# A change to a kernel

A Trainium2 kernel in raw Bass. Each change is traced through the code before it is run; then its result is given, and at the end why.

## The inputs

From the reference program:

~~~python
D_MODEL = 1024
BATCH = 1
SEQ = 512
DEPTH = 1
MOBA_HEADS = 8
MOBA_HEAD_DIM = 64
MOBA_BLOCK = 256
MOBA_TOPK = 3
MOBA_Q_CHUNK = 16
MOBA_WIDTH = MOBA_HEADS * MOBA_HEAD_DIM
DIFF_HEADS = 4
DIFF_HEAD_DIM = 64
DIFF_Q_BLOCK = 128
DIFF_WIDTH = DIFF_HEADS * 2 * DIFF_HEAD_DIM
N_BRANCHES = 2
IN_COLS = 3 * MOBA_WIDTH + 3 * DIFF_WIDTH + N_BRANCHES * D_MODEL
D_FF = -(-8 * D_MODEL // (3 * 256)) * 256
NORM_EPS = 1e-6
SUBLN_EPS = 1e-5
ALIBI_MAX_BIAS = 8.0
NEG = -1e30
CHUNK = 64
N_MEM = 256
MEM_HEADS = 4
MEM_HEAD_DIM = D_MODEL // MEM_HEADS
MIX_WIDTH = D_MODEL
HG_WIDTH = MIX_WIDTH // 2
HG_HEADS = 4
HG_HEAD_DIM = HG_WIDTH // HG_HEADS
SB_WIDTH = MIX_WIDTH - HG_WIDTH
SB_HEADS = 8
SB_HEAD_DIM = SB_WIDTH // SB_HEADS
SB_BLOCK = 128
D_FF_2 = 2816
IN_COLS_2 = 4 * HG_WIDTH + 3 * SB_WIDTH
EPS = 1e-6
_drawn_inputs = setup_inputs
def setup_inputs(seed=0):
    out = dict(first_inputs(seed))
    for name, value in second_inputs(seed + 1).items():
        if name != "x":
            out[name + "_2"] = value
    return out
def setup_inputs(seed=0):
    import zlib
    import numpy as np
    out = dict(_drawn_inputs(seed))
    spreads = {}
    factors = {'lam_q1': 8.0,
     'ffn1_norm_2': 8.0,
     'mix_norm_2': 4.5,
     'hg_gnorm_2': 8.0,
     'sb_gnorm_2': 46.897,
     'mem_q_norm_2': 8.0,
     'mem_kv_norm_2': 8.0,
     'ffn2_norm_2': 25.719}
    for name, (base, spread) in spreads.items():
        noise = np.random.default_rng([zlib.crc32(name.encode()), seed]).standard_normal(out[name].shape)
        drawn = base * np.exp(spread * noise) if base else spread * noise
        out[name] = __import__('jax').numpy.asarray(drawn.astype(out[name].dtype))
    for name, factor in factors.items():
        out[name] = (out[name] * factor).astype(out[name].dtype)
    return out
~~~

## The kernel

This version passes the check below. Parts that the changes do not touch are left out, as marked.

~~~python
import math
from contextlib import ExitStack
import numpy as np
import concourse.bass as bass
from concourse import mybir
F32 = mybir.dt.float32
F32R = mybir.dt.float32r
U32 = mybir.dt.uint32
ALU = mybir.AluOpType
ACT = mybir.ActivationFunctionType
AX = mybir.AxisListType
P = 128
T = 512
D = 1024
KD = D // P
# ... lines 16 to 18 left out
NRAW = 4
NSPL = 3
NTILE = 23
LEVELS = (64, 32, 16, 8, 4, 2, 1)
# ... lines 23 to 32 left out
PARTS = ((3, 2), (1, 0))
# ... lines 34 to 38 left out
COL, ROWS = {}, 0
for _name, _n in GAINS:
    COL[_name] = ROWS
# ... lines 42 to 51 left out
    def inc(self, name, key=None, by=1):
        n = self.count[name] = self.count.get(name, 0) + by
        if key is not None:
            self.value[name, key] = n
        return self.handle.get(name), by
    def at(self, name, key):
        return self.handle.get(name), self.value.get((name, key), 0)
# ... lines 59 to 62 left out
        self.engine, self.passed = engine, {}
    def wait_ge(self, sem, value):
        if sem is not None and self.passed.get(sem.name, 0) < value:
            self.passed[sem.name] = value
            self.engine.wait_ge(sem, value)
class Blank:
    def wait_ge(self, *a, **k):
        return self
# ... lines 71 to 74 left out
class Ring:
    def __init__(self, items):
        self.free = [(i, ()) for i in items]
        self.slot, self.after = {}, {}
    def take(self, key):
        self.slot[key], self.after[key] = self.free.pop(0)
    def give(self, key, *after):
        assert all(i != self.slot[key] for i, _ in self.free)
        self.free.append((self.slot[key], after))
# ... lines 84 to 87 left out
class Plan:
    def __init__(self, total):
        self.total = total
# ... lines 91 to 97 stand in the diff
    def dma(self):
        self.step("weight_dma", self.n_dma)
        self.n_dma += 1
    def split_to(self, n):
# ... lines 102 to 116 stand in the diff
            self.step("mm", len(self.groups) - 1, k)
        if ahead:
            self.split_to(n + cnt + NSPL)
        return [("mm", n + i) for i in range(cnt)]
    def bank(self, key):
        self.banks.take(key)
        return key
    def square(self, acc, c, src, cols, ev):
# ... lines 125 to 135 left out
    def feed(self, gen, c, gcol, free):
        key = ("n", gen)
        self.step("feed", gen, c, gcol + c, free)
        if gen in SUMMED:
# ... lines 140 to 148 left out
    def rstd(self, key, acc, ev, ones, eps, cols=T):
# ... lines 150 to 152 left out
        self.tiles.take(("R", key))
# ... lines 154 to 157 left out
    def norm(self, gen):
        if gen not in self.held:
            self.held[gen] = True
            self.rstd(("n", gen), None if gen in SUMMED else ("n", gen), ("acc_last", ("n", gen)), "onesD", 0)
        return ("n", gen)
# ... lines 163 to 174 stand in the diff
        return [self.normed(gen, p[0], b, mm, *p[3:]) for p, b, mm in zip(ps, banks, mms)]
    def turn(self, src, ev, dst, n):
        self.bank(("tb", dst))
# ... lines 178 to 182 left out
    def split_tile(self, src, ev, buf, gen, n):
        self.step("split_tile", src, ev, buf, gen, n, self.gfree if buf == "G" else self.hfree)
    def scores(self, u, i, q, k):
        slope = [DIFF_S[u - 4]] * 2 if u >= 4 else MOBA_S[2 * u:2 * u + 2]
        free = [self.held.get(("L", half), ()) for half in range(2)]
        for half in range(2):
            self.bank(("sc", (u, half), i))
        self.step("scores", u, i, slope, q, k, free)
        for half in range(2):
            self.banks.give(("sc", (u, half), i), ("lg", ((u, half), i)))
    def turn_probs(self, u, name, parts, ev, lo=LO):
        bank = self.bank(("tp", u, name))
        free = [e for _, _, PT in parts for e in self.held.get(("PT", PT), ())]
# ... lines 196 to 205 left out
        for half in range(2):
            self.tiles.take(("bias", (u, half)))
        self.scores(u, 3, q, k)
        self.scores(u, 2, q, k)
        for half in range(2):
            self.step("peak", (u, half), half, 0)
        yield
        for half in range(2):
# ... lines 214 to 219 left out
        for half in range(2):
            self.tiles.give(("bias", (u, half)), ("lg", ((u, half), 0)))
        for half in range(2):
            self.step("peak", (u, half), half, 1)
        yield "first"
        for half in range(2):
            self.step("exps", (u, half), half, 1)
        for part in range(2):
# ... lines 228 to 233 left out
        bank = ("ub", u)
# ... lines 235 to 269 left out
        self.tiles.give(("R", key), ("y", key))
# ... lines 271 to 273 left out
        def step():
            for r in sorted(running, key=lambda r: {"first": 0, None: 1, "last": 2}[r[1]]):
                r[1] = next(r[0], running)
            running[:] = [r for r in running if r[1] is not running]
# ... lines 278 to 290 left out
    def ffn(self, gen, gate, g0, up, u0, down, evac, third0):
        R = None
        for n, (f0, nf) in enumerate(THIRDS):
            G = third0 + n
            for f in range(nf):
# ... lines 296 to 299 left out
                if n == f == 0 and gen in SUMMED:
                    sums = iter(range(-1, KD))
                    def before():
# ... lines 303 to 305 left out
                    mg, mu = self.mtiles([sg, su], ("H", gen, 0), [bg, bu], before=before)
                    before()
                elif n == f == 0:
                    mg, mu = self.mtiles([sg, su], ("H", gen, 0), [bg, bu])
                else:
                    mg, = self.mtiles([sg], ("H", gen, 0), [bg])
                t, go = self.normed(gen, ("gt", key), bg, mg, 1.0, "Silu")
                R = self.norm(gen)
                self.step("gate_r", key, go, R)
                if not n == f == 0:
                    mu, = self.mtiles([su], ("H", gen, 0), [bu])
                self.step("gate_up", key, mu, bu)
                self.banks.give(bu, ("gu", key))
                self.split_tile(("gt", key), ("gu", key), "G", G, f)
                self.tiles.give(("gt", key), ("xl", ("G", G, f)))
# ... lines 321 to 327 stand in the diff
                mm, = self.mtiles([(down, f0, nf, mt * P)], ("G", G, 0), [b])
                evac(n, mt, b, mm)
            self.gfree = (mm,)
    def post_norm(self, gen, outs, acc, acc_ev, gcol, nextcol, heads):
        cols = [u * 256 + d * P for u in heads for d in range(2)]
        made = [self.memory_mtile(cols[0])]
        self.rstd(("post", gen), acc, acc_ev, "onesD", 0)
        free = self.hfree
# ... lines 336 to 343 left out
        self.tiles.give(("R", ("post", gen)), ("post", (gen, KD - 1)))
        for i, u in enumerate(heads):
            self.memory_pair(("mk", u), made[2 * i:2 * i + 2])
    def memory_mtile(self, c0, ahead=True):
        b = self.bank(("mb", c0))
        mm, = self.mtiles([("mem_w_kv_2", 0, KD, c0)], ("M", 0, 0), [b], 256, ahead=ahead)
# ... lines 350 to 352 left out
        for d, (b, mm) in enumerate(made):
            self.step("memory_pair", key, d, b, mm)
            self.banks.give(b, ("mp", (key, d)))
    def add_x(self, gen, scale, nextcol):
        free = self.hfree
        def evac(mt, b, mm, part=0, last=True):
            before = ("x", (gen, mt, part - 1)) if part else ("x", (gen - 1, mt))
            self.step("add_x", gen, mt, b, mm, scale, before, None if last else part)
            self.banks.give(b, ("x", (gen, mt)) if last else ("x", (gen, mt, part)))
            if last:
                self.feed(gen, mt, nextcol, free)
        return evac
    def half_ffn(self, gen, gu, down, nextcol, third0):
        evac = []
        def down_evac(n, mt, b, mm):
            if not evac:
# ... lines 369 to 375 stand in the diff
        rest = list(rest)
        def before():
            fn = rest.pop(0) if rest else None
            if fn is not None:
                fn()
        for first, n in GROUPS:
            banks = [self.bank(("ob", gen, mt)) for mt in range(first, first + n)]
            mms = self.mtiles([(name, 0, KD, mt * P) for mt in range(first, first + n)], ("G", G, 0), banks, before=before)
            for i, mm in enumerate(mms):
                evac(first + i, banks[i], mm)
        self.gfree = (mm,)
# ... lines 387 to 421 left out
        self.tiles.give(("R", "mem"), ("mr", 0))
    def first_block(self, turn):
# ... lines 424 to 434 left out
        mem = self.memory_in()
# ... lines 436 to 447 left out
            def project(i):
                if u == 0 and i == 2:
                    gate(*early[0])
                    return None
                if u == 0 and i == 0:
                    return self.hgroup(0, ps[0:2], lambda: next(turn, None))
                if u == 0:
                    more_consts()
                    return self.hgroup(0, ps[2:3])
                if u == 4 and i == 2:
                    more_small()
                if (ORDER.index(u), i) in MEM_AT:
                    next(mem, None)
                return self.hgroup(0, [ps[i]])
            return [lambda i=i: project(i) for i in range(3)], lambda done: self.softmax_unit(u, *done)
        self.pipeline([unit(u) for u in ORDER], [lambda g=g: gate(*g) and None for g in early[1:]])
        for _ in mem:
# ... lines 465 to 469 left out
            self.split_tile(key, ev, "H", "m", c)
            self.tiles.give(key, ("xl", ("H", "m", c)))
            ready.append(c)
        merged = []
        for mt in range(KD):
# ... lines 475 to 482 left out
                mm, = self.mtiles([(name, 0, 4, mt * P)], ("G", 0, 4 * br), [b])
# ... lines 484 to 494 left out
        self.gfree = (mm,)
        outs = []
        for first, n in GROUPS:
# ... lines 498 to 506 left out
        self.hfree = (mm,)
        self.post_norm(1, outs, "oacc1", ev, COL["norm_mix_post_g"], COL["norm_ffn_pre_g"], (0, 1))
        outs, state = [], []
        def evac(third, mt, b, mm):
            key = ("o", 2, mt)
            if third == 0:
                self.tiles.take(key)
            self.step("down", key, third, b, mm)
            ev = ("dn", (mt, third))
            self.banks.give(b, ev)
            if third == 2:
                outs.append((key, ev))
                state.append(self.square("oacc2", mt, key, T, ev))
# ... lines 520 to 522 left out
        free = [self.held.get(("L", half), ()) for half in range(2)]
# ... lines 524 to 528 left out
    def stick_unit(self, u, q, k, vr):
        self.stick_part(u, 0, q, k)
        v = self.turn(*vr, ("tv", u), 4)
        yield
        self.step("stick_exp", u, 0)
# ... lines 534 to 551 stand in the diff
        self.tiles.give(v[0], mm)
        ev = self.square(key, 0, bank, T, mm)
# ... lines 554 to 558 left out
    def prepare(self, u, n, q, f):
# ... lines 560 to 599 left out
        kt = self.turn(("kd", u), ("kd", u), ("kt", u), 3)
# ... lines 601 to 608 left out
        bank = self.bank(("gub", u))
        mm = ("go", u)
# ... lines 611 to 622 left out
        self.tiles.give(g, ("og", u))
# ... lines 624 to 626 left out
        free = self.held.get(("L", u % 2), ())
# ... lines 628 to 651 left out
    def second_block(self):
        self.half_ffn(2, "ffn1_w_gu_2", "ffn1_w_down_2", COL["mix_norm_2"], 4)
        self.out_gate = [None] * 4
# ... lines 655 to 672 stand in the diff
                self.mem_v[u] = (("mv", u), ("mp", (("mv", u), 1)))
# ... lines 674 to 680 stand in the diff
            def project(d):
                if u < 3 and d == 1:
                    turned(u)
                if u == 3 and d == 0:
                    half(3, 0)
                return self.hgroup(4, [(("mqr", u, d), "mem_w_q_2", u * 256 + d * P, 0.0625)])
            return [lambda d=d: project(d) for d in range(2)], lambda done: self.memory_unit(u, *done)
        step = self.pipeline([memory(u) for u in range(4)], [lambda: half(3, 1)], True)
# ... lines 689 to 727 stand in the diff
    def run(self):
        self.step("first_consts")
        self.tiles.take("gain0")
        self.bank("gain0")
        self.step("gain0")
        self.tiles.give("gain0", ("g0", 0))
# ... lines 734 to 743 left out
        turn = self.turns()
        for _ in range(EARLY):
            next(turn)
# ... lines 747 to 752 stand in the diff
    def tile(self, key):
        return self.mem["TS"][:, self.plan.tiles.slot[key], :]
    def bank(self, key):
        return self.mem["PS"][self.plan.banks.slot[key]]
# ... lines 757 to 764 left out
    def tile_free(self, key):
        return self.plan.tiles.after[key]
    def bank_free(self, key):
        return self.plan.banks.after[key]
    def x_hi(self, xs, k, cols):
# ... lines 770 to 775 stand in the diff
    return slice(PO[j], PO[j] + P * (4 - j))
def turned(m, bk, parts):
# ... lines 778 to 785 left out
    i, half = b
    c, n = {3: (SLO[3], T), 2: (SLO[0], T), 1: (SLO[1], 256)}[i]
    return m["L"][half][:, c:c + n - cut], bk[:, 0:n - cut]
def tensor_program(e, sg, plan, m):
    g, at = Gate(e), Homes(plan, m)
    ident = m["ident"]
    def wait_all(events):
        for ev in events:
            g.wait_ge(*sg.at(*ev))
    def gain0():
        bk = at.bank("gain0")
        g.wait_ge(*sg.at("ident", 0))
        g.wait_ge(*sg.at("d_first", 0))
        e.transpose(bk[:, 0:KD], at.tile("gain0")[0:KD, 0:P], ident[0:KD, 0:KD]).then_inc(*sg.inc("g0", 0))
# ... lines 800 to 808 left out
        bk, f = at.bank(("tx", c)), (c % 2) * P
# ... lines 810 to 815 left out
    def memory_turn(c):
        v = at.tile(("ml", c)).rearrange("p (i f) -> p i f", i=2)
        bk = at.bank(("mt", c))
        g.wait_ge(*sg.at(f"d_mem{c}", c))
        wait_all(at.bank_free(("mt", c)))
        for a in range(2):
            for j in range(2):
# ... lines 823 to 834 stand in the diff
            g.wait_ge(*sg.at("xh", (xs[0], xs[1], xs[2] + k)))
            e.matmul(bk, wh, xh, start=k == 0, stop=False)
            g.wait_ge(*sg.at("lo", n + i))
            e.matmul(bk, wl, xh, start=False, stop=False)
# ... lines 839 to 845 stand in the diff
        if c == 0:
            wait_all(at.bank_free(("stat", key)))
        e.matmul(at.bank(("stat", key)), m["onesD"], at.tile((key, c)), start=c == 0, stop=c == KD - 1).then_inc(
            *(sg.inc("ssq", (key, c)) if c < KD - 1 else sg.inc("stat", key)))
    def rstd(key, acc, ev, ones, eps, cols):
        if acc is None:
            return
        bk = at.bank(("stat", key))
        g.wait_ge(*sg.at(*(("ones", 0) if ones == "onesD" else ("const", 0))))
# ... lines 855 to 857 left out
    def turn(src, ev, dst, n):
        bk, t = at.bank(("tb", dst)), at.tile(src)
# ... lines 860 to 868 left out
        for half in range(2):
# ... lines 870 to 874 left out
        bk, c = at.bank(("tp", u, name)), 0
        g.wait_ge(*sg.at(*ev))
        wait_all(at.bank_free(("tp", u, name)))
        for half, j, _ in parts:
# ... lines 879 to 913 left out
        H, E, bk = LEVELS[n], at.tile(("E", u, n)), at.bank(("lv", u, n))
# ... lines 915 to 923 left out
        bk, F, Q = at.bank(("dg", u)), at.tile(f[0]), at.tile(q[0])
# ... lines 925 to 932 left out
        bk, K, V = at.bank(("kv", u)), at.tile(kt[0]), at.tile(v[0])
# ... lines 934 to 941 left out
        bk, V, St, B, At = at.bank(("gub", u)), at.tile(v[0]), at.tile(("St", u)), at.tile(("B", u)), m["AT"][:, u % 2, :]
# ... lines 943 to 953 left out
        bk, kv = at.bank(("ms", u, p)), at.tile(("mk", u))
# ... lines 955 to 964 left out
    def memory_probs(u, j, free):
        bk, L = at.bank(("mj", u, j)), m["L"][u % 2]
# ... lines 967 to 971 left out
    def memory_values(u, d, v):
        bk, V, PT = at.bank(("mo", 2 * u + d)), at.tile(v[0]), m["PT"][u % 2]
        g.wait_ge(*sg.at(*v[1]))
        wait_all(at.bank_free(("mo", 2 * u + d)))
        for j in range(2):
            g.wait_ge(*sg.at("mq", (u, j)))
# ... lines 978 to 1006 stand in the diff
def scalar_program(e, sg, plan, m):
    g, at = Gate(e), Homes(plan, m)
    G, S, X = m["G"], m["SM"], m["X"]
    tables = []
    def wait_all(events):
        for ev in events:
            g.wait_ge(*sg.at(*ev))
    def explog():
# ... lines 1015 to 1026 stand in the diff
        wait_all(free)
        e.activation(m["HH"][:, c, :], X[:, c, :], ACT.Copy, scale=G[:, gcol:gcol + 1]).then_inc(*sg.inc("xh", ("H", gen, c)))
    def square(acc, home, src, cols, ev):
        g.wait_ge(*sg.at(*ev))
        wait_all(at.tile_free(home))
        e.activation(at.tile(home)[:, 0:cols], at.view(src)[:, 0:cols], ACT.Square).then_inc(*sg.inc("sq", home))
    def rstd(key, acc, ev, ones, eps, cols):
        bk, r = at.bank(("stat", key))[:, 0:cols], at.tile(("R", key))[:, 0:cols]
        explog()
        g.wait_ge(*sg.at("stat", key))
        g.wait_ge(*sg.at("ones", 0))
        wait_all(at.tile_free(("R", key)))
# ... lines 1039 to 1050 stand in the diff
        e.activation(at.tile(key), at.bank(bank), ACT.Copy).then_inc(*sg.inc("pl", key))
    def turn(src, ev, dst, n):
        g.wait_ge(*sg.at("tn", dst))
        wait_all(at.tile_free(dst))
        e.activation(at.tile(dst)[:, 0:n * P], at.bank(("tb", dst))[:, 0:n * P], ACT.Copy).then_inc(*sg.inc("td", dst))
    def split_tile(src, ev, buf, gen, n, free):
# ... lines 1057 to 1073 left out
        st, L = m["ST"][:, half, :], m["L"][half]
# ... lines 1075 to 1105 left out
        e.activation(v, v, ACT.Exp, scale=-1.0).then_inc(*sg.inc("sw", (u, part)))
# ... lines 1107 to 1111 left out
    def prepare(u, n, q, f):
        E = at.tile(("E", u, n))
# ... lines 1114 to 1116 left out
    def k_decay(u, f):
        E = at.tile(("kd", u))
# ... lines 1119 to 1131 left out
    def memory_scores(u, p, q0, q1, free, tot):
        L, st, bk = m["L"][u % 2], m["ST"][:, u % 2, :], at.bank(("ms", u, p))
# ... lines 1134 to 1136 left out
        for a in range(2):
            i = 2 * p + a
            o = e.activation(L[:, i * 256:(i + 1) * 256], bk[:, a * 256:(a + 1) * 256], ACT.Exp,
                             bias=st[:, 4 + i:5 + i], accum_out=st[:, 8 + i:9 + i])
        o.then_inc(*sg.inc("me", (u, p)))
    def memory_probs(u, j, free):
# ... lines 1143 to 1167 stand in the diff
        if i:
            y = m["O"][h][:, i, a * T:(a + 1) * T]
# ... lines 1170 to 1180 stand in the diff
def vector_program(e, sg, plan, m):
    g, at = Gate(e), Homes(plan, m)
    G, S, X = m["G"], m["SM"], m["X"]
    def wait_all(events):
        for ev in events:
            g.wait_ge(*sg.at(*ev))
    def gain0():
        g.wait_ge(*sg.at("g0", 0))
        e.tensor_copy(G[:, 0:KD], at.bank("gain0")[:, 0:KD]).then_inc(*sg.inc("gain", 0))
# ... lines 1190 to 1192 left out
    def small_terms():
# ... lines 1194 to 1216 left out
        e.reduce_sum(S[:, 25:26], lam[:, 2, :], axis=AX.X).then_inc(*sg.inc("lam", 0))
        g.wait_ge(*sg.at("st_b", 1))
        e.tensor_tensor(S[:, 28:29], S[:, 27:28], S[:, 26:27], ALU.subtract).then_inc(*sg.inc("st_v"))
        g.wait_ge(*sg.last("st_v"))
        e.tensor_scalar(S[:, 29:30], S[:, 28:29], -LAM_INIT, None, ALU.add).then_inc(*sg.inc("small", 0))
    def consts(i):
        if i == 2:
            g.wait_ge(*sg.at("ident", 0))
# ... lines 1225 to 1234 stand in the diff
        e.tensor_copy(X[:, c, :], at.bank(("tx", c))).then_inc(*sg.inc("x", (0, c)))
    def feed(gen, c, gcol, free):
        g.wait_ge(*sg.at("xh", ("H", gen, c)))
        g.wait_ge(*sg.at("x", (gen, c)))
        e.scalar_tensor_tensor(m["HL"][:, c, :], X[:, c, :], G[:, gcol:gcol + 1], m["HH"][:, c, :].bitcast(F32),
                               ALU.mult, ALU.subtract).then_inc(*sg.inc("xl", ("H", gen, c)))
    def square_last(acc, c, cols):
# ... lines 1242 to 1244 left out
        e.tensor_tensor(a, a, s, ALU.add).then_inc(*sg.inc("acc_last", acc))
    def rstd(key, acc, ev, ones, eps, cols):
        bk, R, a = at.bank(("stat", key))[:, 0:cols], at.tile(("R", key))[:, 0:cols], at.tile(("Ra", key))[:, 0:cols]
        g.wait_ge(*sg.at("rs", key))
        wait_all(at.tile_free(("Ra", key)))
        e.scalar_tensor_tensor(a, R, 4.0, R, ALU.mult, ALU.mult).then_inc(*sg.inc("rv"))
        g.wait_ge(*sg.last("rv"))
# ... lines 1252 to 1258 stand in the diff
        e.scalar_tensor_tensor(at.tile(key), at.bank(bank), scale, at.tile(("R", R)), ALU.mult, ALU.mult).then_inc(*sg.inc("pj", key))
    def split_tile(src, ev, buf, gen, n, free):
        g.wait_ge(*sg.at("xh", (buf, gen, n)))
        g.wait_ge(*sg.at(*ev))
        wait_all(free)
        e.tensor_tensor(m[buf + "L"][:, n, :], at.view(src), m[buf + "H"][:, n, :].bitcast(F32), ALU.subtract).then_inc(
# ... lines 1265 to 1282 left out
        for half in range(2):
# ... lines 1284 to 1287 left out
            e.tensor_tensor_reduce(out=m["L"][half][:, rows_of(i)], in0=at.bank(("sc", key, i))[:, 0:n],
                                   in1=at.tile(("bias", key))[:, 384 - i * P:T], scale=1.0, scalar=-3.0e38,
                                   op0=ALU.add, op1=ALU.max, accum_out=m["ST"][:, half, i:i + 1]).then_inc(*sg.inc("lg", (key, i)))
# ... lines 1291 to 1295 left out
        st, L, c = m["ST"][:, half, :], m["L"][half], PARTS[part][-1]
# ... lines 1297 to 1304 left out
        st, L, c = m["ST"][:, half, :], m["L"], PARTS[part][-1]
# ... lines 1306 to 1344 left out
        t, mt = at.tile(key), key[2]
# ... lines 1346 to 1356 left out
        e.scalar_tensor_tensor(y, y, G[:, gcol:gcol + 1], at.tile(("R", ("post", gen))), ALU.mult, ALU.mult).then_inc(
            *sg.inc("post", (gen, c)))
# ... lines 1359 to 1389 left out
    def prepare(u, n, q, f):
        H = LEVELS[n]
        E, K, Q = (blocks(at.tile(x), 2 * H) for x in (("E", u, n), f[0], q[0]))
# ... lines 1393 to 1398 left out
        H = LEVELS[n]
# ... lines 1400 to 1408 left out
    def k_decay(u, f):
        E = at.tile(("kd", u))
# ... lines 1411 to 1423 left out
        bk, St, tot = at.bank(("kv", u)), at.tile(("St", u)), m["ST"][:, u % 2, 0:4]
# ... lines 1425 to 1432 left out
    def out_gate(u, gate, gev):
        y = at.tile(("y", ("g", u)))
        g.wait_ge(*sg.at("y", ("g", u)))
        g.wait_ge(*sg.at(*gev))
        e.tensor_tensor(y, y, at.tile(gate), ALU.mult).then_inc(*sg.inc("og", u))
    def memory_scores(u, p, q0, q1, free, tot):
        st, bk = m["ST"][:, u % 2, :], at.bank(("ms", u, p))
# ... lines 1440 to 1444 left out
    def memory_scaled(u):
        L, st = m["L"][u % 2], m["ST"][:, u % 2, :]
# ... lines 1447 to 1452 left out
        o.then_inc(*sg.inc("mn", u))
    def add_half(key, b, mm):
# ... lines 1455 to 1475 stand in the diff
        if i == 0:
            y = m["O"][h][:, 0, a * T:(a + 1) * T]
            g.wait_ge(*sg.at("fR", h))
            g.wait_ge(*sg.at("oc", (h, KD - 1)))
            e.tensor_scalar(y, y, m["ST"][:, h, 0:1], None, ALU.mult).then_inc(*sg.inc("ov", (h, a)))
    todo = dict(gain0=gain0, gain1=gain1, small_terms=small_terms, consts=consts, split=split, turn_x=turn_x, feed=feed,
                square_last=square_last, rstd=rstd, normed=normed, split_tile=split_tile, memory_lo=memory_lo, memory_r=memory_r,
                memory_pair=memory_pair, scores=scores, peak=peak, scaled=scaled, combine=combine, turn_probs=turn_probs,
# ... lines 1484 to 1490 stand in the diff
def pool_program(e, sg, plan, m):
    g, at = Gate(e), Homes(plan, m)
    def wait_all(events):
        for ev in events:
            g.wait_ge(*sg.at(*ev))
    def fill(ap, value):
        e.memset(ap, value).then_inc(*sg.inc("fill"))
        g.wait_ge(*sg.last("fill"))
# ... lines 1499 to 1558 left out
        e.tensor_tensor(t, t, at.tile(("R", R)), ALU.mult).then_inc(*sg.inc("gr", key))
    def prepare(u, n, q, f):
        H = LEVELS[n]
        B, E = blocks(at.tile(("B", u)), 2 * H), blocks(at.tile(("E", u, n)), 2 * H)
        edge = B[:, :, H - 1:H].to_broadcast([P, T // (2 * H), H])
        g.wait_ge(*sg.at("dB", u))
        wait_all(at.tile_free(("E", u, n)))
        e.tensor_tensor(E[:, :, 0:H], edge, B[:, :, 0:H], ALU.subtract)
        e.tensor_tensor(E[:, :, H:2 * H], B[:, :, H:2 * H], edge, ALU.subtract).then_inc(*sg.inc("eb", (u, n)))
    def k_decay(u, f):
        B, E = blocks(at.tile(("B", u)), P), blocks(at.tile(("kd", u)), P)
# ... lines 1570 to 1583 stand in the diff
def sync_program(e, sg, plan, m, dram, out):
    g, at = Gate(e), Homes(plan, m)
# ... lines 1586 to 1588 left out
    def wait_all(events):
        for ev in events:
            g.wait_ge(*sg.at(*ev))
# ... lines 1592 to 1594 left out
    def gain0():
        e.dma_start(at.tile("gain0")[0:KD, 0:P], rows("norm_mix_pre_g")).then_inc(*sg.inc("d_first", 0, 16))
    def load_x(c):
# ... lines 1598 to 1602 left out
    def small_loads():
        t = at.tile("small")
        wait_all(at.tile_free("small"))
        for i, (name, n) in enumerate(GAINS[1:]):
            a = COL[name] - KD
            e.dma_start(t[a:a + n, 0:P], rows("hg_lb_raw_2" if name == "lb" else name)).then_inc(*sg.inc(f"d_gain{i}", i, 16))
        lam = t[:, P:P + 256].rearrange("p (k f) -> p k f", k=4)
# ... lines 1610 to 1616 stand in the diff
        e.dma_start(m["RAW"][:, n % NRAW, 0:kt, :], src).then_inc(*sg.inc(f"d_raw{n % NRAW}", n, 16))
    def memory_load(c):
# ... lines 1619 to 1629 stand in the diff
    for h in range(2):
        for i in range(2):
# ... lines 1632 to 1637 left out
        mem = {}
        mem["RAW"] = sb("RAW", [P, NRAW, KD, P])
        mem["WH"] = sb("WH", [P, NSPL, KD, P], F32R)
        mem["WL"] = sb("WL", [P, NSPL, KD, P], F32R)
# ... lines 1642 to 1646 left out
        mem["X"] = sb("X", [P, KD, T])
# ... lines 1648 to 1661 left out
        mem["G"] = sb("G", [P, 128])
        mem["eps"] = sb("eps", [P, 2])
# ... lines 1664 to 1714 left out
~~~

## The check

Each version is built for the chip and then run in the instruction-level simulator with its race detector on. The run must end, and the outputs must be finite and agree with the reference within bounds. A version can fail by a data race, a semaphore race, a deadlock, NaN or inf, wrong values, a read of memory that it has not written, or a refusal by the build. The simulator fills memory that was never written with NaN and refuses most reads of bytes that still belong to an earlier tile. The race detector takes semaphore waits and drains, with what follows from them, as order. Queue order serves between TensorE's matmuls and transposes, except in the row-tile case below; on another engine it does not order a compute instruction's write after an earlier compute instruction's read, whatever the distance. It also counts as data races, when nothing orders them, two engines on one PSUM bank and 32-partition quadrant, reads included; two matmuls from different row tiles of one tiling mode into one bank and quadrant; and two Pool instructions in which different Q7 cores both read or both write the same 16 partitions, the cores being counted from each operand's start partition. A wait on an engine's compute instruction covers its earlier compute instructions. Most reads of SBUF or PSUM bytes last written under another tensor's name are refused, padding included.

## Change 1, to the kernel above

~~~diff
--- before.py
+++ after.py
@@ -91,7 +91,7 @@
         self.steps, self.weights, self.groups = [], [], []
         self.tiles, self.banks = Ring(range(NTILE)), Ring(range(8))
         self.n_dma = self.n_split = 0
-        self.held, self.hfree, self.gfree = {}, (), ()
+        self.held, self.hfree, self.gfree, self.due = {}, (), (), []
         self.run()
     def step(self, *a):
         self.steps.append(a)
@@ -102,15 +102,15 @@
         while self.n_split < min(self.total, n):
             while self.n_dma < min(self.total, self.n_split + NRAW):
                 self.dma()
-            self.step("split", self.n_split)
+            self.step("split", self.n_split, self.hfree)
             self.n_split += 1
             if self.n_dma < self.total:
                 self.dma()
-    def mtiles(self, specs, xs, banks, cols=T, ahead=True, before=None, col0=0):
+    def mtiles(self, specs, xs, banks, cols=T, ahead=True, before=None):
         n, cnt, kt = len(self.weights), len(specs), specs[0][2]
         self.weights += specs
         self.split_to(n + NSPL)
-        self.groups.append((n, cnt, xs, banks, cols, kt, col0))
+        self.groups.append((n, cnt, xs, banks, slice(0, cols), kt))
         for k in range(kt):
             if before:
                 before()
@@ -163,12 +163,20 @@
     def end_norm(self, gen, *after):
         self.hfree = (("mm", len(self.weights) - 1),)
         self.tiles.give(("R", ("n", gen)), *after)
-    def normed(self, gen, key, bank, mm, scale=1.0, func=None):
+    def normed(self, gen, key, bank, mm, scale=1.0, func=None, later=False):
         R = self.norm(gen)
         self.tiles.take(key)
-        self.step("normed", key, bank, mm, scale, func, R)
+        self.step("normed", key, bank, mm, scale, R)
         self.banks.give(bank, ("pj", key))
+        if func and later:
+            self.due.append((key, func))
+        elif func:
+            self.step("func", key, func)
         return key, ("fn", key) if func else ("pj", key)
+    def due_funcs(self):
+        for a in self.due:
+            self.step("func", *a)
+        self.due = []
     def hgroup(self, gen, ps, before=None):
         banks = [self.bank(("pb", key)) for key, *_ in ps]
         mms = self.mtiles([(name, 0, KD, c0) for _, name, c0, *_ in ps], ("H", gen, 0), banks, ahead=len(ps) > 1, before=before)
@@ -321,7 +329,7 @@
             if n == 2:
                 self.end_norm(gen, ("pj", ("gt", (G, nf - 1))), ("gr", (G, nf - 1)))
             if n == 2 and gen == 5:
-                self.last_down(down, f0, nf, G)
+                self.last_down(down, f0, nf, G, evac)
                 return
             for mt in range(KD):
                 b = self.bank(("db", G, mt))
@@ -369,7 +377,7 @@
                 evac.append(self.add_x(gen + 1, 0.5, nextcol))
             if n == 2 and mt == 0:
                 evac[0] = self.add_x(gen + 1, 0.5, nextcol)
-            evac[0](mt, b, mm, n, n == 2)
+            evac[0](mt, b, mm, n, n == 2 and nextcol is not None)
         self.ffn(gen, gu, 0, gu, FF, down, down_evac, third0)
     def out_proj(self, gen, name, G, nextcol, rest):
         evac = self.add_x(gen, 1.0, nextcol)
@@ -534,18 +542,20 @@
         self.stick_part(u, 1, q, k)
         self.tiles.give(q[0], ("sk", (u, STICK[1][-1])))
         self.tiles.give(k[0], ("sk", (u, STICK[1][-1])))
-        yield
-        yield
+        if u == 3:
+            yield
+        yield "last"
         self.step("stick_exp", u, 1)
-        yield
+        yield "first"
         key, ev = ("t", u), ("sw", (u, 1))
         a = self.turn_probs(key, "a", [(0, 0, 0)], ev, SLO)
         b = self.turn_probs(key, "b", [(0, 1, 0), (0, 3, 0)], ev, SLO)
+        yield "first"
         c = self.turn_probs(key, "c", [(1, 0, 1)], ev, SLO)
         d = self.turn_probs(key, "d", [(1, 1, 1), (1, 3, 1)], ev, SLO)
         e = self.turn_probs(key, "e", [(0, 2, 0), (1, 2, 1)], ev, SLO)
         self.held["L", 0] = self.held["L", 1] = (("tp", (key, "e")),)
-        yield
+        yield "first"
         bank, mm = self.bank(("tub", u)), ("vl", (key, 1))
         self.values(key, [(0, slice(0, 64), ("PT", 0)), (1, slice(64, P), ("PT", 1))], v, bank, [[a, b, e, b], [c, d, e, d]])
         self.held["PT", 0] = self.held["PT", 1] = (mm,)
@@ -655,18 +665,20 @@
         self.mem_v = [None] * 4
         made = {}
         def project(key, c0, *how):
+            self.due_funcs()
             return self.hgroup(3, [(key, "w_in_2", c0, *how)])
         def out_gate(u):
-            self.out_gate[u], = project(("og", u), 1536 + u * P, 1.0, "Silu")
+            self.out_gate[u], = project(("og", u), 1536 + u * P, 1.0, "Silu", True)
         def gated(u):
             c = u * P
-            return ([lambda: project(("gq", u), c), lambda: project(("gf", u), 512 + c, 1.0, "Sigmoid"),
+            return ([lambda: project(("gq", u), c), lambda: project(("gf", u), 512 + c, 1.0, "Sigmoid", True),
                      lambda: project(("gi", u), 1024 + c)], lambda done: self.gated_unit(u, *done))
         def stick(u):
             c = u * P
             return ([lambda: out_gate(u)] * (u < 3) + [lambda: project(("tq", u), 2048 + c, 0.125), lambda: project(("tk", u), 2560 + c),
                                                        lambda: project(("ti", u), 3072 + c)], lambda done: self.stick_unit(u, *done))
         def half(u, d):
+            self.due_funcs()
             made[u, d] = self.memory_mtile(D + u * 256 + d * P)
             if d:
                 self.memory_pair(("mv", u), [made[u, 0], made[u, 1]])
@@ -674,7 +686,7 @@
         def turned(u):
             self.mem_v[u] = self.turn(*self.mem_v[u], ("mvt", u), 4)
         step = self.pipeline([f(u) for u in range(4) for f in (gated, stick)],
-                             [lambda: out_gate(3)] + [lambda u=u, d=d: half(u, d) for u in range(3) for d in range(2)], True)
+                             [lambda: half(0, 0), lambda: out_gate(3)] + [lambda u=u, d=d: half(u, d) for u, d in HALVES], True)
         self.end_norm(3, ("pj", ("og", 3)))
         self.out_proj(4, "w_out_2", 7, COL["mem_q_norm_2"], [step])
         def memory(u):
@@ -689,39 +701,42 @@
         self.end_norm(4, ("pj", ("mqr", 3, 1)))
         self.out_proj(5, "mem_w_o_2", 8, COL["ffn2_norm_2"], [step, None, lambda: turned(3), None, step])
         self.half_ffn(5, "ffn2_w_gu_2", "ffn2_w_down_2", None, 9)
-    def last_down(self, down, f0, nf, G):
+    def last_down(self, down, f0, nf, G, evac):
+        for a in range(2):
+            self.tiles.take(("grow", a))
+            self.tiles.take(("sj", a))
+        self.step("gain_rows")
+        for mt in range(KD):
+            b = self.bank(("db", G, mt))
+            mm, = self.mtiles([(down, f0, 2, mt * P)], ("G", G, 0), [b])
+            if mt == 0:
+                n = len(self.weights) - 1 + KD
+            evac(2, mt, b, mm)
         for h in range(2):
             for mt in range(KD):
                 key = (h, mt)
                 b = self.bank(("lb", key))
-                mm, = self.mtiles([(down, f0, nf, mt * P)], ("G", G, 0), [b], 256, col0=256 * h)
-                if h and mt == 0:
-                    self.finish(0)
-                self.step("add_half", key, b, mm)
+                if h == 0:
+                    self.weights.append((down, f0 + 2, nf - 2, mt * P, mt))
+                self.groups.append((n + mt, 1, ("G", G, 2), [b], slice(256 * h, 256 * h + 256), nf - 2))
+                for k in range(nf - 2):
+                    self.step("mm", len(self.groups) - 1, k)
+                self.step("add_half", key, b, ("mm", n + mt if h == 0 else ("h", n + mt)))
                 self.banks.give(b, ("xo", key))
+                self.split_to(n + mt + NSPL + 1)
                 if mt:
                     self.turn_half((h, mt - 1))
-                self.tiles.take(("fg", key))
-                self.step("final_gain", key)
-                self.tiles.take(("so", key))
-                self.step("square_half", key)
-                if 0 < mt < KD - 1:
-                    self.step("square_half_add", key)
-                    self.tiles.give(("so", key), ("ao", key))
+                elif h:
+                    self.turn_half((0, KD - 1))
+                    self.finish(0)
+        self.turn_half((1, KD - 1))
         self.finish(1)
     def turn_half(self, key):
         self.bank(("to", key))
         self.step("turn_half", key, self.held["L", 0] + self.held["L", 1] + self.held["PT", 0] + self.held["PT", 1])
-        self.tiles.give(("fg", key), ("to", key))
         self.banks.give(("to", key), ("oc", key))
     def finish(self, h):
-        self.bank(("fin", h))
         self.step("finish", h)
-        self.tiles.give(("so", (h, 0)), ("fin", h))
-        self.tiles.give(("so", (h, KD - 1)), ("fin", h))
-        self.turn_half((h, KD - 1))
-        self.step("finish_r", h)
-        self.banks.give(("fin", h), ("fR", h))
         for i in range(2):
             for a in range(2):
                 self.step("store", h, i, a)
@@ -747,6 +762,7 @@
         self.first_block(turn)
         self.second_block()
 ORDER = (0, 4, 5, 6, 7, 1, 2, 3)
+HALVES = ((0, 1), (1, 0), (1, 1), (2, 0), (2, 1))
 class Homes:
     def __init__(self, plan, mem):
         self.plan, self.mem = plan, mem
@@ -770,6 +786,11 @@
         return self.mem[xs[0] + "H"][:, xs[2] + k, cols]
     def x_lo(self, xs, k, cols):
         return self.mem[xs[0] + "L"][:, xs[2] + k, cols]
+    def weight(self, n, part):
+        _, _, kt, _, *home = self.plan.weights[n]
+        if home:
+            return self.mem["H" + part][:, home[0], 0:kt * P].rearrange("p (k f) -> p k f", f=P)
+        return self.mem["W" + part][:, n % NSPL, 0:kt, :]
 def blocks(ap, h):
     return ap.rearrange("p (m h) -> p m h", h=h)
 def pieces(j):
@@ -823,12 +844,11 @@
                 i = e.transpose(bk[:, (2 * a + j) * P:(2 * a + j + 1) * P], v[:, j, a * P:(a + 1) * P], ident)
         i.then_inc(*sg.inc("mt", c))
     def mm(gid, k):
-        n, cnt, xs, banks, cols, kt, col0 = plan.groups[gid]
-        xh, xl = at.x_hi(xs, k, slice(col0, col0 + cols)), at.x_lo(xs, k, slice(col0, col0 + cols))
+        n, cnt, xs, banks, cols, kt = plan.groups[gid]
+        xh, xl = at.x_hi(xs, k, cols), at.x_lo(xs, k, cols)
         for i in range(cnt):
-            s = (n + i) % NSPL
-            bk = at.bank(banks[i])[:, 0:cols]
-            wh, wl = m["WH"][:, s, k, :], m["WL"][:, s, k, :]
+            bk = at.bank(banks[i])[:, 0:cols.stop - cols.start]
+            wh, wl = at.weight(n + i, "H")[:, k, :], at.weight(n + i, "L")[:, k, :]
             if k == 0:
                 wait_all(at.bank_free(banks[i]))
             g.wait_ge(*sg.at("hi", n + i))
@@ -839,7 +859,7 @@
             g.wait_ge(*sg.at("xl", (xs[0], xs[1], xs[2] + k)))
             last = e.matmul(bk, wh, xl, start=False, stop=k == kt - 1)
             if k == kt - 1:
-                last.then_inc(*sg.inc("mm", n + i))
+                last.then_inc(*sg.inc("mm", ("h", n + i) if cols.start else n + i))
     def sum_square(key, c):
         g.wait_ge(*sg.at("ones", 0))
         g.wait_ge(*sg.at("sq", (key, c)))
@@ -978,29 +998,18 @@
             o = e.matmul(bk, V[:, (2 * d + j) * P:(2 * d + j + 1) * P], PT[:, j * T:(j + 1) * T], start=j == 0, stop=j == 1)
         o.then_inc(*sg.inc("mo", 2 * u + d))
     def turn_half(key, free):
-        bk, t = at.bank(("to", key)), at.tile(("fg", key))
-        g.wait_ge(*sg.at("fg", key))
+        h, mt = key
+        bk = at.bank(("to", key))
+        g.wait_ge(*sg.at("xo", key))
         wait_all(at.bank_free(("to", key)))
-        for j in range(2):
-            i = e.transpose(bk[:, j * P:(j + 1) * P], t[:, j * P:(j + 1) * P], ident)
-        i.then_inc(*sg.inc("to", key))
-    def finish(h):
-        bk = at.bank(("fin", h))
-        g.wait_ge(*sg.at("ao", (h, KD - 2)))
-        wait_all(at.bank_free(("fin", h)))
-        for c in (0, KD - 1):
-            t = at.tile(("so", (h, c)))
-            if c:
-                g.wait_ge(*sg.at("so", (h, c)))
-            for j in range(2):
-                o = e.matmul(bk[:, j:j + 1], t[:, j * P:(j + 1) * P], m["onesD"][:, 0:1], start=c == j == 0, stop=c > 0,
-                             skip_group_check=True)
-        o.then_inc(*sg.inc("fin", h))
+        for i in range(2):
+            o = e.transpose(bk[:, i * P:(i + 1) * P], m["X"][:, mt, (2 * h + i) * P:(2 * h + i + 1) * P], ident)
+        o.then_inc(*sg.inc("to", key))
     todo = dict(gain0=gain0, gain1=gain1, turn_x=turn_x, memory_turn=memory_turn, mm=mm, sum_square=sum_square,
                 rstd=rstd, turn=turn, scores=scores,
                 turn_probs=turn_probs, values=values, stick_part=stick_part, level=level,
                 diagonal=diagonal, state=state, gated_out=gated_out, memory_scores=memory_scores, memory_probs=memory_probs,
-                memory_values=memory_values, turn_half=turn_half, finish=finish)
+                memory_values=memory_values, turn_half=turn_half)
     for kind, *a in plan.steps:
         if kind in todo:
             todo[kind](*a)
@@ -1015,12 +1024,14 @@
         if not tables:
             tables.append(EXPLOG)
             load_tables(e, EXPLOG)
-    def split(n):
-        kt, s = plan.weights[n][2], n % NSPL
+    def split(n, free):
+        kt = plan.weights[n][2]
         g.wait_ge(*sg.at(f"d_raw{n % NRAW}", n))
-        if n >= NSPL:
+        if len(plan.weights[n]) > 4:
+            wait_all(free)
+        elif n >= NSPL:
             g.wait_ge(*sg.at("mm", n - NSPL))
-        e.activation(m["WH"][:, s, 0:kt, :], m["RAW"][:, n % NRAW, 0:kt, :], ACT.Copy).then_inc(*sg.inc("hi", n))
+        e.activation(at.weight(n, "H"), m["RAW"][:, n % NRAW, 0:kt, :], ACT.Copy).then_inc(*sg.inc("hi", n))
     def feed(gen, c, gcol, free):
         g.wait_ge(*sg.at("x", (gen, c)))
         g.wait_ge(*sg.at("gain", 0 if gen == 0 else 1))
@@ -1039,12 +1050,11 @@
         e.activation(r, bk, ACT.Ln, bias=m["eps"][:, eps:eps + 1], scale=4.0).then_inc(*sg.inc("rs"))
         g.wait_ge(*sg.last("rs"))
         e.activation(r, r, ACT.Exp, scale=-0.5).then_inc(*sg.inc("rs", key))
-    def normed(key, bank, mm, scale, func, R):
-        if func is not None:
-            tables.clear()
-            t = at.tile(key)
-            g.wait_ge(*sg.at("pj", key))
-            e.activation(t, t, ACT.Silu if func == "Silu" else ACT.Sigmoid).then_inc(*sg.inc("fn", key))
+    def func(key, name):
+        tables.clear()
+        t = at.tile(key)
+        g.wait_ge(*sg.at("pj", key))
+        e.activation(t, t, ACT.Silu if name == "Silu" else ACT.Sigmoid).then_inc(*sg.inc("fn", key))
     def plain(key, bank, mm):
         g.wait_ge(*sg.at(*mm))
         wait_all(at.tile_free(key))
@@ -1143,25 +1153,25 @@
         g.wait_ge(*sg.at("mj", (u, j)))
         wait_all(free)
         e.activation(m["PT"][u % 2][:, j * T:(j + 1) * T], at.bank(("mj", u, j)), ACT.Copy).then_inc(*sg.inc("mq", (u, j)))
-    def final_gain(key):
+    def turn_half(key, free):
+        h, mt = key
         if key == (0, 0):
             explog()
-    def square_half(key):
-        h, mt = key
-        g.wait_ge(*sg.at("xo", key))
-        wait_all(at.tile_free(("so", key)))
-        e.activation(at.tile(("so", key))[:, 0:256], X[:, mt, 256 * h:256 * h + 256], ACT.Square).then_inc(*sg.inc("so", key))
-    def turn_half(key, free):
-        h, mt = key
         g.wait_ge(*sg.at("to", key))
-        wait_all(free)
-        e.activation(m["O"][h][:, :, mt * P:(mt + 1) * P], blocks(at.bank(("to", key))[:, 0:256], P),
-                     ACT.Copy).then_inc(*sg.inc("oc", key))
+        for i in range(2):
+            wait_all(at.tile_free(("sj", i)))
+        if h or mt >= 4:
+            g.wait_ge(*sg.at("os", (h, mt - 4) if mt >= 4 else (0, mt + 4)))
+        for i in range(2):
+            c = 16 * h + 8 * i + mt
+            o = e.activation(at.tile(("sj", i))[:, mt % 4 * P:(mt % 4 + 1) * P], at.bank(("to", key))[:, i * P:(i + 1) * P], ACT.Square, scale=1 / 32,
+                             accum_out=S[:, c:c + 1])
+        o.then_inc(*sg.inc("os", key))
     def finish(h):
-        r, bk = m["ST"][:, h, 0:2], at.bank(("fin", h))
+        r = m["ST"][:, h, 0:2]
         explog()
-        g.wait_ge(*sg.at("fin", h))
-        e.activation(r, bk[:, 0:2], ACT.Ln, bias=m["eps"][:, 0:1], scale=4.0).then_inc(*sg.inc("fr"))
+        g.wait_ge(*sg.at("ms_", h))
+        e.activation(r, m["ST"][:, h, 4:6], ACT.Ln, bias=m["eps"][:, 0:1], scale=4.0).then_inc(*sg.inc("fr"))
         g.wait_ge(*sg.last("fr"))
         e.activation(r, r, ACT.Exp, scale=-0.5).then_inc(*sg.inc("fr", h))
     def store(h, i, a):
@@ -1170,11 +1180,10 @@
             g.wait_ge(*sg.at("fR", h))
             g.wait_ge(*sg.at("oc", (h, KD - 1)))
             e.activation(y, y, ACT.Copy, scale=m["ST"][:, h, i:i + 1]).then_inc(*sg.inc("oa", (h, a)))
-    todo = dict(split=split, feed=feed, square=square, rstd=rstd, normed=normed, plain=plain, turn=turn, split_tile=split_tile,
+    todo = dict(split=split, feed=feed, square=square, rstd=rstd, func=func, plain=plain, turn=turn, split_tile=split_tile,
                 memory_hi=memory_hi, small_terms=small_terms, exps=exps, turn_probs=turn_probs, stick_part=stick_part,
                 stick_exp=stick_exp, decay=decay, prepare=prepare, k_decay=k_decay, q_decay=q_decay,
-                memory_scores=memory_scores, memory_probs=memory_probs, final_gain=final_gain, square_half=square_half,
-                turn_half=turn_half, finish=finish, store=store)
+                memory_scores=memory_scores, memory_probs=memory_probs, turn_half=turn_half, finish=finish, store=store)
     for kind, *a in plan.steps:
         if kind in todo:
             todo[kind](*a)
@@ -1225,10 +1234,12 @@
             e.tensor_copy(m["identr"], m["ident"])
             g.wait_ge(*sg.at("upper", 0))
             e.tensor_copy(m["negmask"], m["AT"][:, 0, 0:P]).then_inc(*sg.inc("mask", 0))
-    def split(n):
-        kt, s = plan.weights[n][2], n % NSPL
+    def split(n, free):
+        kt = plan.weights[n][2]
         g.wait_ge(*sg.at("hi", n))
-        e.tensor_tensor(m["WL"][:, s, 0:kt, :], m["RAW"][:, n % NRAW, 0:kt, :], m["WH"][:, s, 0:kt, :].bitcast(F32),
+        if len(plan.weights[n]) > 4:
+            wait_all(free)
+        e.tensor_tensor(at.weight(n, "L"), m["RAW"][:, n % NRAW, 0:kt, :], at.weight(n, "H").bitcast(F32),
                         ALU.subtract).then_inc(*sg.inc("lo", n))
     def turn_x(c):
         g.wait_ge(*sg.at("tx", c))
@@ -1252,7 +1263,7 @@
         e.scalar_tensor_tensor(a, bk, 1e-5 if eps else 1e-6, a, ALU.add, ALU.mult).then_inc(*sg.inc("rb", key))
         g.wait_ge(*sg.last("rb"))
         e.scalar_tensor_tensor(R, a, 3.0, R, ALU.subtract, ALU.mult, reverse0=True).then_inc(*sg.inc("R", key))
-    def normed(key, bank, mm, scale, func, R):
+    def normed(key, bank, mm, scale, R):
         g.wait_ge(*sg.at(*mm))
         g.wait_ge(*sg.at("R", R))
         wait_all(at.tile_free(key))
@@ -1455,21 +1466,24 @@
         h, mt = key
         x = X[:, mt, 256 * h:256 * h + 256]
         g.wait_ge(*sg.at(*mm))
-        g.wait_ge(*sg.at("x", (6, mt, 1)))
+        g.wait_ge(*sg.at("x", (6, mt, 2)))
         e.scalar_tensor_tensor(x, at.bank(b)[:, 0:256], 0.5, x, ALU.mult, ALU.add).then_inc(*sg.inc("xo", key))
-    def final_gain(key):
+    def turn_half(key, free):
         h, mt = key
-        i = COL["final_norm_2"] + mt
-        g.wait_ge(*sg.at("xo", key))
-        wait_all(at.tile_free(("fg", key)))
-        e.tensor_scalar(at.tile(("fg", key))[:, 0:256], X[:, mt, 256 * h:256 * h + 256], G[:, i:i + 1], None, ALU.mult).then_inc(
-            *sg.inc("fg", key))
-    def finish_r(h):
-        R, a, bk = m["ST"][:, h, 0:2], m["ST"][:, h, 4:6], at.bank(("fin", h))
+        row = at.tile(("grow", mt // 4))[:, mt % 4 * P:(mt % 4 + 1) * P]
+        g.wait_ge(*sg.at("os", key))
+        g.wait_ge(*sg.at("d_grow", 0))
+        wait_all(free)
+        e.tensor_tensor(m["O"][h][:, :, mt * P:(mt + 1) * P], blocks(at.bank(("to", key))[:, 0:256], P),
+                        row.unsqueeze(1).to_broadcast([P, 2, P]), ALU.mult).then_inc(*sg.inc("oc", key))
+    def finish(h):
+        R, mean, a = m["ST"][:, h, 0:2], m["ST"][:, h, 4:6], m["ST"][:, h, 8:10]
+        g.wait_ge(*sg.at("os", (h, KD - 1)))
+        e.reduce_sum(mean, S[:, 16 * h:16 * h + 16].rearrange("p (i c) -> p i c", c=KD), axis=AX.X).then_inc(*sg.inc("ms_", h))
         g.wait_ge(*sg.at("fr", h))
         e.scalar_tensor_tensor(a, R, 4.0, R, ALU.mult, ALU.mult).then_inc(*sg.inc("fv"))
         g.wait_ge(*sg.last("fv"))
-        e.scalar_tensor_tensor(a, bk[:, 0:2], 1e-6, a, ALU.add, ALU.mult).then_inc(*sg.inc("fv"))
+        e.scalar_tensor_tensor(a, mean, 1e-6, a, ALU.add, ALU.mult).then_inc(*sg.inc("fv"))
         g.wait_ge(*sg.last("fv"))
         e.scalar_tensor_tensor(R, a, 3.0, R, ALU.subtract, ALU.mult, reverse0=True).then_inc(*sg.inc("fR", h))
     def store(h, i, a):
@@ -1484,7 +1498,7 @@
                 head_norm=head_norm, branch=branch, merge_last=merge_last, gate_up=gate_up, down=down, post=post, add_x=add_x,
                 stick_part=stick_part, decay=decay, prepare=prepare, level=level, k_decay=k_decay,
                 diagonal=diagonal, q_decay=q_decay, state=state, out_gate=out_gate, memory_scores=memory_scores,
-                memory_scaled=memory_scaled, add_half=add_half, final_gain=final_gain, finish_r=finish_r, store=store)
+                memory_scaled=memory_scaled, add_half=add_half, turn_half=turn_half, finish=finish, store=store)
     for kind, *a in plan.steps:
         if kind in todo:
             todo[kind](*a)
@@ -1570,14 +1584,8 @@
         g.wait_ge(*sg.at("dB", u))
         wait_all(at.tile_free(("kd", u)))
         e.tensor_tensor(E, B[:, :, P - 1:P].to_broadcast([P, 4, P]), B, ALU.subtract).then_inc(*sg.inc("eb", (u, 7)))
-    def square_half_add(key):
-        h, mt = key
-        a, s = at.tile(("so", (h, 0)))[:, 0:256], at.tile(("so", key))[:, 0:256]
-        g.wait_ge(*sg.at("so", key))
-        g.wait_ge(*(sg.at("so", (h, 0)) if mt == 1 else sg.at("ao", (h, mt - 1))))
-        e.tensor_tensor(a, a, s, ALU.add).then_inc(*sg.inc("ao", key))
     todo = dict(first_consts=first_consts, consts=consts, square_add=square_add, scores=scores, merge=merge, gate_r=gate_r,
-                prepare=prepare, k_decay=k_decay, square_half_add=square_half_add)
+                prepare=prepare, k_decay=k_decay)
     for kind, *a in plan.steps:
         if kind in todo:
             todo[kind](*a)
@@ -1610,7 +1618,7 @@
         for k, name in enumerate(("lam_q1", "lam_k1", "lam_q2", "lam_k2")):
             e.dma_start(lam[:, k, :], dram[name][0, :].partition_broadcast(P)).then_inc(*sg.inc(f"d_lam{k}", k, 16))
     def weight_dma(n):
-        name, k0, kt, c0 = plan.weights[n]
+        name, k0, kt, c0 = plan.weights[n][:4]
         src = dram[name].rearrange("(c p) n -> p c n", p=P)[:, k0:k0 + kt, c0:c0 + P]
         if n >= NRAW:
             g.wait_ge(*sg.at("lo", n - NRAW))
@@ -1619,11 +1627,17 @@
         v = at.tile(("ml", c)).rearrange("p (i f) -> p i f", i=2)
         wait_all(at.tile_free(("ml", c)))
         e.dma_start(v, md[:, :, c * P:(c + 2) * P]).then_inc(*sg.inc(f"d_mem{c}", c, 16))
+    def gain_rows():
+        for a in range(2):
+            wait_all(at.tile_free(("grow", a)))
+        for a in range(2):
+            e.dma_start(at.tile(("grow", a)), dram["final_norm_2"][a * T:(a + 1) * T].partition_broadcast(P)).then_inc(
+                *sg.inc("d_grow", 0, 16))
     def store(h, i, a):
         c = slice(a * T, (a + 1) * T)
         g.wait_ge(*sg.at("oa" if i else "ov", (h, a)))
         e.dma_start(od[:, 2 * h + i, c], m["O"][h][:, i, c]).then_inc(*sg.inc(f"d_out{h}{i}{a}", 0, 16))
-    todo = dict(gain0=gain0, load_x=load_x, small_loads=small_loads, weight_dma=weight_dma, memory_load=memory_load, store=store)
+    todo = dict(gain0=gain0, load_x=load_x, small_loads=small_loads, weight_dma=weight_dma, memory_load=memory_load, gain_rows=gain_rows, store=store)
     for kind, *a in plan.steps:
         if kind in todo:
             todo[kind](*a)
~~~

### Trace

1. Hunks in order.
- Plan gains `due`; `split` carries `hfree`; `cols` becomes a slice; the activation of `normed` becomes a step `func`, deferrable.
- `last_down` gets `evac`; the third part of gen 5 signals `("x",(6,mt,2))`.
- `stick_unit` yields change; `HALVES` reorders fillers.
- New `last_down`: eight groups of 2 k-chunks, then eight weights housed in HH/HL and used for both halves; tiles `grow`, `sj`.
- `Homes.weight`, the `mm` key `("h",n)`, transposes straight from X.
- Scalar: `split`, `func`, `turn_half` (Square, `accum_out` into S, semaphore `os`), `finish` (`ms_`).
- Vector: `split`, `add_half`, `turn_half` (`oc`), `finish`.
- Pool loses `square_half_add`; sync gains `gain_rows` (`d_grow`).

2. Weight indices. Call the first new weight W. At `mt == 0`, `len(self.weights) - 1` is W, so `n` = W+8. The first loop appends W..W+7, the h=0 loop W+8..W+15, so `n + mt` names the housed weight of `mt`. `mtiles` at mt=7 runs `split_to(W+7+1+3)`, which splits through W+10. In the h=0 loop trip 0 needs W+8 and splits through W+11; trip 3 needs W+11 and splits through W+14; trip 4 reaches W+15; later calls are capped by `total`. Every split step precedes its matmul step.

3. Could HH be overwritten while still read? Split W+8 is planned in the `ahead` call of mt=5 (`n + cnt + NSPL` = W+9). `end_norm` ran before `last_down`, so `hfree` is `("mm", W-1)`, the last up projection, which reads H. Both `split` functions run `wait_all(free)`. Vector's HL write also waits on `("hi", n)`. Earlier `feed` accesses to HH/HL precede those matmuls through `xh`/`xl`. With `nextcol` None, `last` is False and no new `feed` touches H. The dropped wait on `("mm", n - NSPL)` guarded a WH slot that housed weights never use.

4. Shape of the home: `[:, home[0], 0:kt * P]` in a 512-column row needs `nf - 2` ≤ 4... or not. THIRDS is left out. 2816/128 = 22 chunks in three parts gives a largest part of at least 8 and, as RAW holds `KD` = 8 chunks, each part at most 8. The third part is therefore at least 22−16 = 6 and at most 8. `kt` = nf−2 lies in 4..6, and `kt * P` is 512, 640 or 768. The row length of HH is left out, but `feed` writes `m["HH"][:, c, :]` from `X[:, c, :]`, so it is T = 512. Only the split 8, 8, 6 fits; 7 or 8 would slice past the row. The printed lines do not give the value. The choice of 2 in `(down, f0, 2, ...)` matches 6−4 exactly, a full 512 row.

5. Semaphore keys for `mm`. First loop: `cols.start` = 0, keys W+mt. h=0: slice(0,256), key `n+mt`; h=1: start 256, key `("h", n+mt)`. `add_half` receives the same forms. G index: `("G", G, 2)` with `xs[2] + k` = 2..nf−1 pairs with rows `f0 + 2` onward. `evac(2, mt, ...)` uses part 2, waits on `("x",(6,mt,1))`, and signals `(6,mt,2)`, which `add_half` now waits on. Each part is scaled by 0.5 once.

6. Transposes from X. `turn_half` waits on `("xo", key)` and reads columns (2h+i)·128: 0..255 for h=0, 256..511 for h=1. `add_half` for h=1 writes only 256..511, disjoint from the h=0 reads. fp32 transpose with `ident` into PSUM is the operand form of `memory_turn`, 256 columns within one bank.

7. PSUM bank `("to", key)`. The Trainium skill, PSUM — Partial Sum Buffer, states that two engines on one bank and quadrant collide even on reads. Scalar waits on `to`; vector waits on `("os", key)`, attached to the second Square, which covers the first. The bank returns on `("oc", key)`. The three engines take turns. Step order: (0,0)..(0,6) in h=0, (0,7) and `finish(0)` at h=1, mt=0, then (1,0)..(1,6), (1,7). At most the `lb` and `to` banks circulate, each given in plan order after steps already placed, so no wait points forward.

8. Scratch `sj`. Key mt writes column block mt%4. (0,4) waits on `os` (0,0); (1,0) on (0,4); (1,3) on (0,7); (1,7) on (1,3). Each is the previous writer of that block and earlier in the queue. Nobody reads `sj`. Four tiles are taken while `("R",…)` and `gt` tiles are already given back; the ring of 23 held the earlier `fg`/`so` tiles at this point, which are gone.

9. Is S free in columns 0..31? c = 16h+8i+mt runs 0..15 and 16..31. The printed lines of `small_terms` use columns 25..29, so S holds constants, and the width of `SM` is left out; printed use reaches column 29, and h=1 needs 32. Earlier readers of S sit in units whose results feed X through vector, tensor and scalar semaphores, and the Square waits on `to`, downstream of all of them; a wait on an engine's compute instruction covers its earlier compute instructions. All 16 columns of a half are written before `reduce_sum`, by `("os",(h,7))`. The `accum_out` form equals that of `memory_scores`, one column per activation.

10. Values. Square with scale 1/32 sums x²/1024, so the reduced value is the mean square. Old: `onesD` matmul, with `1e-6` added directly, also a mean. The Ln/Exp seed and the Newton step are unchanged. After the transpose partitions are tokens, so the gain must vary along the free axis: `row` is `final_norm_2[mt*128:(mt+1)*128]` broadcast, from tile mt//4, block mt%4. `final_norm_2` is indexed 1-D, unlike `dram[name][0, :]` for `lam`; its declared shape is left out.

11. ST accesses in `finish`. `mean` (4:6) is written by vector, read by scalar after `ms_`; `a` moved to 8:10, so the mean survives. Vector's reread of `mean` follows `fr`, which follows `ms_`. R is written after `sg.last("fv")`. Earlier ST users in the memory units lie upstream of X.

12. `d_grow`: two DMAs, counts 16 and 32, key 0 ends at 32. The Trainium skill, DMA: Bandwidth & Descriptors, warns that a partial count on a shared semaphore proves nothing; the only wait is for the full 32, provided `value` holds the final count when vector is emitted. How `sg` is prefilled is left out; sync's own forward waits use the same `at`.

13. O writes moved to vector with `wait_all(free)`; `store` on both engines waits on `("oc",(h,7))`. Vector's tensor_tensor has one PSUM and one SBUF input, which is legal.

14. Deferred `func`. Sigmoid of `gf` is flushed by the next `project` (`gi`), before the unit starts. `og` 0..2 flush at `tq`. `og` 3 is now second among the fillers and the next `half` flushes it. Consumers wait on `("fn", key)`; a deadlock needs a consumer ahead of the flush, and `out_gate` on vector only blocks until scalar arrives. The pipeline body is left out, so the interplay of L/PT sharing under the new yields cannot be run by hand; `held["L"]` is still set straight after group e, with one yield now between b and c.

15. Weighing. No printed line yields a certain fault. Open items rest on omitted lines: nf = 6, the width of SM, and pipeline order with the new yields, the last being the likeliest source of a race or deadlock. The riskiest printed access is the weight split into HH/HL, closed by `wait_all(free)` on `("mm", W-1)`. The version is expected to pass.

Verdict before the run: it passes the check (chance of passing: 66 in 100).

### Result

The version passed the check. It also gave the right result on a Trainium2 chip.

## Why change 1 passed

A near version failed with a data race:

~~~text
PsumBankConflict: PSUM bank conflict (core 0): DVE READ(ps6) and the earlier Activation READ(ps6) both use PSUM bank 6, partitions 0-31, and nothing orders them: the earlier instruction is Activation instruction #978 and engine DVE is only synchronized with Activation instructions through #977.
Prior Instruction I-12757 : ACT Activation wait:S[s_xl]>=134 out=[dt.float32@TS_set+6144:[[11776, 128], [1, 128]], dt.float32@SM_set:[[32, 128], [1, 1]]] in=[dt.float32@ps6_set:[[512, 128], [1, 128]], 0, 0.03125, 0] func=ActivationFunctionType.Square 
[cut]
~~~

From that version to this one:

~~~diff
--- before.py
+++ after.py
@@ -719,5 +719,4 @@
                 if h == 0:
                     self.weights.append((down, f0 + 2, nf - 2, mt * P, mt))
-                    self.split_to(len(self.weights) + NSPL)
                 self.groups.append((n + mt, 1, ("G", G, 2), [b], slice(256 * h, 256 * h + 256), nf - 2))
                 for k in range(nf - 2):
@@ -725,4 +724,5 @@
                 self.step("add_half", key, b, ("mm", n + mt if h == 0 else ("h", n + mt)))
                 self.banks.give(b, ("xo", key))
+                self.split_to(n + mt + NSPL + 1)
                 if mt:
                     self.turn_half((h, mt - 1))
@@ -735,5 +735,5 @@
         self.bank(("to", key))
         self.step("turn_half", key, self.held["L", 0] + self.held["L", 1] + self.held["PT", 0] + self.held["PT", 1])
-        self.banks.give(("to", key), ("oc", key), ("os", key))
+        self.banks.give(("to", key), ("oc", key))
     def finish(self, h):
         self.step("finish", h)
@@ -1159,8 +1159,11 @@
             explog()
         g.wait_ge(*sg.at("to", key))
-        wait_all(at.tile_free(("sj", 0)))
+        for i in range(2):
+            wait_all(at.tile_free(("sj", i)))
+        if h or mt >= 4:
+            g.wait_ge(*sg.at("os", (h, mt - 4) if mt >= 4 else (0, mt + 4)))
         for i in range(2):
             c = 16 * h + 8 * i + mt
-            o = e.activation(at.tile(("sj", i))[:, 0:P], at.bank(("to", key))[:, i * P:(i + 1) * P], ACT.Square, scale=1 / 32,
+            o = e.activation(at.tile(("sj", i))[:, mt % 4 * P:(mt % 4 + 1) * P], at.bank(("to", key))[:, i * P:(i + 1) * P], ACT.Square, scale=1 / 32,
                              accum_out=S[:, c:c + 1])
         o.then_inc(*sg.inc("os", key))
@@ -1469,5 +1472,5 @@
         h, mt = key
         row = at.tile(("grow", mt // 4))[:, mt % 4 * P:(mt % 4 + 1) * P]
-        g.wait_ge(*sg.at("to", key))
+        g.wait_ge(*sg.at("os", key))
         g.wait_ge(*sg.at("d_grow", 0))
         wait_all(free)
~~~

The most fragile new access is PSUM bank `("to", key)`. Before the change only scalar's Copy read it. Now scalar's two Squares and vector's `tensor_tensor` both read columns 0..255.

The deciding rule is the check's: two engines on one bank and quadrant race, reads included. The Trainium skill, PSUM — Partial Sum Buffer, agrees: a ScalarE read overlapping a VectorE read raises `PSUM_COLLISION` and mostly returns wrong data.

The line that keeps it right is `g.wait_ge(*sg.at("os", key))` in vector's `turn_half`. `os` is incremented by the second Square, and the wait covers the first.

The near version waited on `("to", key)` there, so one transpose released both engines. Its message names a DVE read and an Activation read of bank 6. I-12757 is a Square with scale 0.03125 = 1/32, accumulating into the start of `SM_set`, which fits c = 0, key (0, 0). The DVE instruction is cut from the message; it is likely vector's `turn_half` multiply. The near version on a chip: not run.

With the wait in place, `oc` follows `os`, so `self.banks.give(("to", key), ("oc", key))` can drop `("os", key)` and the next writer of the bank still follows both readers.

The trace in hindsight. Step 7 decided it: it stated the read-against-read rule and closed it with vector's wait on `("os", key)`. Step 15 ranked the HH/HL weight split as riskiest; the near run failed at step 7's bank instead.

Resting on left-out lines: step 4 (`THIRDS`, nf = 6 inferred), step 9 (width and earlier readers of S), step 10 (shape of `final_norm_2`), step 12 (prefill of `sg`), step 14 (pipeline body, so which call flushes `og` 3). The pass settles these for this build. The message's `SM_set:[[32, 128], [1, 1]]` shows a row of 32 in the near version, exactly columns 0..31.

To carry over. When a change gives a PSUM bank and quadrant a second reading engine, check that one reader is ordered after the other's completion by semaphore waits or drains, with what follows from them, and not only after the matmul or transpose that filled the bank. The bank's release must then follow both readers.
